# A change to a kernel

A Trainium2 kernel in raw Bass. Each change is traced through the code before it is run; then its result is given, and at the end why.

## The inputs

From the reference program:

~~~python
D_MODEL = 1024
BATCH = 1
SEQ = 512
DEPTH = 1
GMLP_WIDTH = 512
GMLP_GROUPS = 8
GMLP_HEAD = GMLP_WIDTH // GMLP_GROUPS
CHUNK = 128
S5_WIDTH = 256
S5_GROUP_CH = 16
S5_GROUPS = S5_WIDTH // S5_GROUP_CH
S5_STATE = 64
P_TOTAL = 2 * GMLP_WIDTH + S5_WIDTH + 2 * D_MODEL
N_EXPERTS = 16
CAPACITY_FACTOR = 2
EXPERT_FF = 2048
EPS = 1e-6
D_MIX = D_MODEL
D_LRU = D_MIX // 2
LRU_HEADS = 8
LRU_HEAD_DIM = D_LRU // LRU_HEADS
LRU_CONV = 4
LRU_C = 8.0
D_RET = D_MIX - D_LRU
RET_HEADS = 4
RET_HEAD_DIM = D_RET // RET_HEADS
RET_CHUNK = 128
ROPE_BASE = 10000.0
D_IN = 2 * D_LRU + 4 * D_RET
SPLITS = (D_LRU, 2 * D_LRU, 2 * D_LRU + D_RET, 2 * D_LRU + 2 * D_RET, 2 * D_LRU + 3 * D_RET)
D_FF = 3 * D_MODEL
FFN_CONV = 3
NORM_EPS = 1e-6
_drawn_inputs = setup_inputs
def setup_inputs(seed=0):
    out = dict(first_inputs(seed))
    for name, value in second_inputs(seed + 1).items():
        if name != "x":
            out[name + "_2"] = value
    return out
def setup_inputs(seed=0):
    import zlib
    import numpy as np
    out = dict(_drawn_inputs(seed))
    spreads = {}
    factors = {'b_gate': 5.367,
     'gmlp_ln_g': 4.205,
     'gmlp_ln_b': 3.741,
     's5_lam_re': 64.0,
     's5_b_re': 2.79,
     's5_b_im': 2.812,
     's5_c_im': 2.756,
     's5_b_glu': 8.0,
     'norm2_g': 2.862,
     'lru_gate_a_b_2': 29.639,
     'lru_gate_x_b_2': 8.0,
     'ret_norm_gain_2': 3.051,
     'ffn_conv_b_2': 4.537,
     'lru_norm_gain_2': 2.677}
    for name, (base, spread) in spreads.items():
        noise = np.random.default_rng([zlib.crc32(name.encode()), seed]).standard_normal(out[name].shape)
        drawn = base * np.exp(spread * noise) if base else spread * noise
        out[name] = __import__('jax').numpy.asarray(drawn.astype(out[name].dtype))
    for name, factor in factors.items():
        out[name] = (out[name] * factor).astype(out[name].dtype)
    return out
~~~

## The kernel

This version passes the check below. Parts that the changes do not touch are left out, as marked.

~~~python
import math
from contextlib import ExitStack
import concourse.bass as bass
import concourse.mybir as mybir
import numpy as np
from concourse.alu_op_type import AluOpType as ALU
F32 = mybir.dt.float32
F32R = mybir.dt.float32r
U32 = mybir.dt.uint32
ACT = mybir.ActivationFunctionType
AX = mybir.AxisListType
P = 128
SEQ, D = 512, 1024
NT, KD = SEQ // P, D // P
# ... lines 15 to 19 left out
NE, CAP, FF = 16, 64, 2048
# ... lines 21 to 38 left out
def constants():
# ... lines 40 to 47 left out
    for e in range(NE):
        c[e, C_MSK + e * CAP:C_MSK + (e + 1) * CAP] = 1.0
# ... lines 50 to 97 left out
class Chain:
    def __init__(self, eng, sem):
        self.eng, self.sem, self.n, self.base = eng, sem, 0, None
# ... lines 101 to 106 left out
    def after(self, n):
# ... lines 108 to 121 left out
def second_chunks(w):
# ... lines 123 to 127 left out
    for k in range(2):
        second += [half[k] for half in halves]
# ... lines 130 to 135 left out
def build(nc, w, out):
    ctx = ExitStack()
    with ctx:
        BASE = 16512
        def at(name, shape, dt, off):
            return nc.alloc_sbuf_tensor_at(name, shape, dt, offset=BASE + int(off * 1024))
        sems, chains = {}, {}
        def sem(name):
            if name not in sems:
                sems[name] = ctx.enter_context(nc.semaphore(name))
            return sems[name]
# ... lines 147 to 150 left out
        xh = at("xh", [P, KD, SEQ], F32R, 64)
        xl = at("xl", [P, KD, SEQ], F32R, 80)
# ... lines 153 to 156 left out
        B = 102
        xt = at("xt", [P, KD, SEQ], F32, B + 89)
# ... lines 159 to 185 left out
        T2 = at("T2", [P, 2, SG, NB], F32, B + 8)
        Sn = at("Sn", [P, 2, SG, NB], F32, B + 8)
        WT = at("WT", [P, 2, SG, NB], F32, B + 76)
        RD = at("RD", [P, SG, NB], F32, B + 84)
        DS = at("DS", [P, 2, SG, NB], F32, B + 92)
        ga = [at(f"ga{h}", [P, 4, SEQ], F32, B + (44, 60)[h]) for h in range(2)]
        gb = [at(f"gb{h}", [P, 4, SEQ], F32, B + (52, 76)[h]) for h in range(2)]
        uT = at("uT", [P, 4, SEQ], F32, B + 68)
        ztmp = at("ztmp", [P, 4, SEQ], F32, B)
        bah = at("bah", [P, 4, SEQ], F32R, B + 36)
        bal = at("bal", [P, 4, SEQ], F32R, B + 84)
        yblk = at("yblk", [P, BL, P], F32, B + 92)
        ytok = at("ytok", [P, NT, SW], F32, 16)
        yT = at("yT", [P, 2, SEQ], F32, B + 68)
        sg = at("sg", [P, 2, SEQ], F32, B + 72)
        bbh = at("bbh", [P, 2, SEQ], F32R, B + 92)
        bbl = at("bbl", [P, 2, SEQ], F32R, B + 96)
        htk = at("htk", [P, NT, D], F32, B + 73)
        wr = at("wr", [P, KD, NE], F32, B + 32)
        wrg = at("wrg", [P, KD, 32], F32, B + 32.5)
        s1 = at("s1", [P, NT, P], F32, B + 34)
        sqx = at("sqx", [P, KD, SEQ], F32, B + 57)
        part = at("part", [P, P], F32, B + 51)
        cst2 = at("cst2", [P, NCONST - NSMALL], F32, B + 38)
        iota = cst2[:, C_IOTA - NSMALL:C_IOTA - NSMALL + SEQ]
        msk = cst2[0:NE, C_MSK - NSMALL:C_MSK - NSMALL + NE * CAP]
        lgw = at("lg", [P, NT, 32], F32, B + 44)
        lg = lgw[:, :, 0:NE]
        st = at("st", [P, 4, NT], F32, B + 44.5)
        rtk = st[:, 3, :]
# ... lines 216 to 224 stand in the diff
        ivc = at("ivc", [P, 2, NE], F32, B + 55.5)
        cur = at("cur", [P, 2, 2], F32, B + 55.75)
        xe = at("xe", [P, KD, P], F32, B + 61)
        hid = at("hid", [P, 1024], F32, B + 65)
        hidT = at("hidT", [P, KD, P], F32, B + 69)
        yy = at("yy", [P, D], F32, B + 45)
        t1 = at("t1", [P, SEQ], F32, B + 49)
        xd = [at(f"xd{j}", [P, 2 * XCH], F32, (0, 32, 102, 64)[j]) for j in range(NXD)]
        xs = [xd[j // 2][:, XCH * (j % 2):XCH * (j % 2) + XCH] for j in range(NXS)]
        x67 = at("x67", [P, 2, XCH], F32, 64)
        xq3 = at("xq3", [P, XCH], F32, B + 73)
        last_home = (xs[4], xs[5], x67[:, :, XCH // 2:], xq3[:])
        kr = at("kr", [P, RH, SEQ], F32, B)
        v2 = at("v2", [P, NT, RH * HD], F32, B + 8)
        gl = at("gl", [P, 4, SEQ], F32, B + 16)
        rl = at("rl", [P, SEQ], F32, B + 16)
        r12 = at("r12", [P, SEQ], F32, B + 24)
        r1 = at("r1", [P, SEQ], F32, B + 28)
        sw = [at(f"sw{j}", [P, 1280], F32, B + (40, 26)[j]) for j in range(2)]
        sel = at("sel", [P, RH, P], F32, B + 46)
        sqs = at("sqs", [P, KD, SEQ], F32, B + 57)
        pick2 = at("pick2", [P, P], F32, B + 32)
        yyh = at("yyh", [P, D], F32R, B + 8)
        yyl = at("yyl", [P, D], F32R, B + 12)
        t1r = at("t1r", [P, SEQ], F32R, B + 53)
        qr = at("qr", [P, RH, SEQ], F32, B + 32)
        qs = at("qs", [P, RH, SEQ], F32, B + 40)
        lx = at("lx", [P, 4, SEQ], F32, B + 48)
        aA = at("aA", [P, 4, SEQ], F32, B + 48)
        ml = at("ml", [P, 4, SEQ], F32R, B + 48)
# ... lines 255 to 279 left out
        ps = ctx.enter_context(nc.psum_tensor("ps", [P, 8, 512], F32))
        PP, QQ = 0, 4
        ident = cst[:, C_ID:C_ID + P]
# ... lines 283 to 326 left out
        def make_hi(act, n, i=None, size=CH):
# ... lines 328 to 333 left out
            act.activation(hi[slot][:, 0:size], raw[:, raw_slot(n), 0:size], ACT.Copy).then_inc(sem("hi_done"), 1)
        def make_lo(dve, n, i=None, size=CH):
# ... lines 336 to 341 left out
            dve.tensor_tensor(lo[slot][:, 0:size], raw[:, raw_slot(n), 0:size], hi[slot][:, 0:size].bitcast(F32),
                              ALU.subtract).then_inc(sem("lo_done"), 1)
        def dense(pe, bank, n0, ktiles, ah, al, token_major, nn=512, i=None, between=None):
# ... lines 345 to 372 left out
        def chunk_mms(pe, n, bank, k0, nk, ah, al, token_major=False, opens=True, closes=True, by_tile=None, each=None,
                      after={}, lo_behind=False):
            slot = ring(n)[0]
            def one(part, m, kk):
# ... lines 377 to 384 left out
                for q, (l, r) in enumerate(ops):
                    mm = pe.matmul(ps[:, bank + m, :], l, r, start=(opens and kk == 0 and part == 0 and q == 0),
                                   stop=(closes and part == 1 and kk == nk - 1))
                return mm
            pe.wait_ge(sem("hi_done"), n + 1)
            if lo_behind:
                for part in range(2):
                    if part == 1:
                        pe.wait_ge(sem("lo_done"), n + 1)
                    for kk in range(nk):
# ... lines 395 to 398 left out
                        if (part, kk) in after:
                            after[part, kk]()
            elif by_tile:
                pe.wait_ge(sem("lo_done"), n + 1)
                for kk in range(nk):
# ... lines 404 to 407 left out
                    if kk in after:
                        after[kk]()
            elif each:
                pe.wait_ge(sem("lo_done"), n + 1)
                for m in range(4):
# ... lines 413 to 417 left out
                    if m in after:
                        after[m]()
            else:
                for part in range(2):
                    if part == 1:
                        pe.wait_ge(sem("lo_done"), n + 1)
                    for m in range(4):
                        for kk in range(nk):
                            mm = one(part, m, kk)
                        if (part, m) in after:
                            after[part, m]()
# ... lines 429 to 437 left out
        def norm_sums(pe, i, bank, tiles=range(KD)):
# ... lines 439 to 450 left out
        def strip(bank, t, c=0):
# ... lines 452 to 505 left out
        def first_pe(pe):
            def tables(q):
# ... lines 508 to 511 left out
                for r in range(2):
                    for g in range(GQ):
                        mm = pe.transpose(ps[:, PP + r, g * P:(g + 1) * P],
                                          V[q % 2][:, r, g].rearrange("p t h -> p (t h)"), ident)
# ... lines 516 to 530 left out
            for k in range(KD):
# ... lines 532 to 535 left out
                for m in range(4):
                    o = ps[:, PP + m, 0:SW]
                    wh, wl = hi[0][:, k * SW:(k + 1) * SW], lo[0][:, k * SW:(k + 1) * SW]
                    ah, al = xh[:, k, m * P:(m + 1) * P], xl[:, k, m * P:(m + 1) * P]
# ... lines 540 to 545 left out
            def spread_first():
                pe.wait_ge(sem("rb_done"), 1)
                strip_spread(pe, rs[0], PP, SW)
                pe.transpose(ps[:, PP, SW + P:SW + 2 * P], rs[0], ident).then_inc(sem("rt_ps"), 1)
            chunk_mms(pe, 1, QQ, 0, 4, xh, xl, True, closes=False,
                      after={(0, 1): spread_first, (0, 2): lambda: pe.wait_ge(sem("nrm_rms"), 1)})
            chunk_mms(pe, 2, QQ, 4, 4, xh, xl, True, opens=False)
            tables(0)
            chunk_mms(pe, 3, QQ, 0, 4, xh, xl, closes=False, after=taken_up_to(pe, 0))
            pe.wait_ge(sem("sblkg_done"), 1)
            pe.wait_ge(sem("hs_done"), 1)
            for g in range(SG):
                mm = pe.transpose(ps[:, PP + 2 + g // 8, (g % 8) * NB:(g % 8 + 1) * NB],
                                  sblkg[:, g * P:(g + 1) * P], ident[0:NB, 0:NB])
            mm.then_inc(sem("u_ps"), 1)
            tables(1)
            chunk_mms(pe, 4, QQ, 4, 4, xh, xl, opens=False)
            tables(2)
            chunk_mms(pe, 5, QQ, 0, 4, xh, xl, closes=False, after=taken_up_to(pe, 4))
            tables(3)
            chunk_mms(pe, 6, QQ, 4, 4, xh, xl, opens=False)
# ... lines 567 to 575 left out
            chunk_mms(pe, 7, QQ, 0, 4, xh, xl, closes=False, after=taken_up_to(pe, 8))
            chunk_mms(pe, 8, QQ, 4, 4, xh, xl, opens=False)
            chunk_mms(pe, 9, QQ, 0, 4, xh, xl, closes=False, after=taken_up_to(pe, 12))
            chunk_mms(pe, 10, QQ, 4, 4, xh, xl, opens=False)
# ... lines 580 to 602 left out
            chunk_mms(pe, 11, QQ, 0, 4, xh, xl, closes=False, after=taken_up_to(pe, 16))
            pe.wait_ge(sem("z_taken"), 4)
            pe.wait_ge(sem("blk_in"), 16 * (NT + 2 * NT))
            for c in range(2):
                for t in range(NT):
                    mm = pe.transpose(ps[:, PP + c, t * P:(t + 1) * P], ytok[:, t, c * P:(c + 1) * P], ident)
# ... lines 609 to 617 left out
            chunk_mms(pe, 12, QQ, 4, 4, xh, xl, opens=False, after={(0, 0): glu})
            pe.wait_ge(sem("sg_done"), 2)
            pe.wait_ge(sem("ba_done"), 4)
            chunk_mms(pe, 13, PP, 0, 4, bah, bal)
            pe.wait_ge(sem("bb_done"), 2)
            chunk_mms(pe, 14, QQ, 0, 2, bbh, bbl, after=taken_up_to(pe, 20))
            pe.wait_ge(sem("mrg_a"), 4)
            chunk_mms(pe, 15, PP, 0, 4, bah, bal)
            pe.wait_ge(sem("mrg_b"), 4)
            chunk_mms(pe, 16, QQ, 0, 2, bbh, bbl)
            pe.wait_ge(sem("mrg_a"), 8)
            pe.wait_ge(sem("part_lo"), 4)
            chunk_mms(pe, 17, PP, 0, 4, xh, xl, closes=False)
            chunk_mms(pe, 18, PP, 4, 4, xh, xl, opens=False, by_tile=("part_lo", 5))
            pe.wait_ge(sem("mrg_b"), 8)
        def first_act(act, a):
            act.wait_ge(sem("prm_in"), 16)
            a(TY[:, 2, :], prm[:, P_DT:P_DT + SG], ACT.Exp).then_inc(sem("exp_done"), 1)
            def x_hi(tiles):
                for k in tiles:
                    act.wait_ge(sem(f"x_in{min(k // 2, 2)}"), 16)
                    a(xh[:, k, :], xin[:, k, :], ACT.Copy, scale=gains[:, 0, k:k + 1]).then_inc(sem("xh_done"), 1)
            def half_hi(j, name):
                h = slice(j * CH // 2, (j + 1) * CH // 2)
                a(hi[0][:, h], raw[:, 0, h], ACT.Copy).then_inc(sem(name), 1)
# ... lines 643 to 659 left out
            a(rtok, ps[:, PP, SW + P:SW + 2 * P:32], ACT.Copy).then_inc(sem("rt_done"), 1)
            a(rb[:].rearrange("p (t c) -> p t c", t=NT), ps[:, PP:PP + NT, SW:SW + P], ACT.Copy).then_inc(sem("spr_out"), 1)
            act.wait_ge(sem("rt_done"), 1)
            for t in range(NT):
                a(stok[:, t, :], ps[:, PP + t, 0:SW], ACT.Copy, scale=rtok[:, t:t + 1]).then_inc(sem("s_tok"), 1)
# ... lines 665 to 668 left out
            def take_tables(q):
                act.wait_ge(sem("v_ps"), q + 1)
                for r in range(2):
                    a(VT[:, r, GQ * q:GQ * q + GQ, :], ps[:, PP + r, :].rearrange("p (g m) -> p g m", g=GQ), ACT.Copy) \
                        .then_inc(sem("vt_done"), 1)
                act.wait_ge(sem("h_ps"), q + 1)
                a(HS[:, q, :], ps[:, PP + 2 + q % 2, 0:15 * SH], ACT.Copy).then_inc(sem("hs_done"), 1)
# ... lines 676 to 678 left out
            a(sblkg[:].rearrange("b (g t h) -> b g t h", g=SG, t=BL),
              sblk[:].rearrange("b (t g h) -> b g t h", t=BL, g=SG), ACT.Copy).then_inc(sem("sblkg_done"), 1)
            act.wait_ge(sem("u_ps"), 1)
            for j in range(2):
                a(U[:, 8 * j:8 * j + 8, :].rearrange("p g b -> p (g b)"), ps[:, PP + 2 + j, :], ACT.Copy) \
# ... lines 684 to 686 left out
            def gate(dst, half, second, name, first):
                for m in range(4):
                    act.wait_ge(sem("qq_taken"), first + m + 1)
                    c = P_BG + 8 * second + 4 * half + m
# ... lines 691 to 701 left out
            for r in range(2):
                for j in range(2):
                    dps = ps[:, PP + 2 * r + j, :].rearrange("p (g b) -> p g b", b=NB)
                    a(DS[0:64, r, 8 * j:8 * j + 8, :], dps[0:64], ACT.Copy).then_inc(sem("ds_done"), 1)
                    a(DS[64:P, r, 8 * j:8 * j + 8, :], dps[64:P, :, ::-1], ACT.Copy).then_inc(sem("ds_done"), 1)
# ... lines 707 to 710 left out
            for r in range(2):
                a(Sn[0:64, r], DS[0:64, r], ACT.Copy).then_inc(sem("sn_done"), 1)
                a(Sn[64:P, r], DS[64:P, r, :, ::-1], ACT.Copy).then_inc(sem("sn_done"), 1)
# ... lines 714 to 722 left out
            for j, m in enumerate(ZQ):
                act.wait_ge(sem("uz_done"), j + 1)
                a(bah[:, m, :], uT[:, m, :], ACT.Copy).then_inc(sem("part_hi"), 1)
# ... lines 726 to 730 left out
            for m in range(2):
                a(bbh[:, m, :], sg[:, m, :], ACT.Copy).then_inc(sem("part_hi"), 1)
# ... lines 733 to 736 left out
            def merged(h):
                for m in range(4 * h, 4 * h + 4):
                    act.wait_ge(sem("mg_done"), m + 1)
                    a(xh[:, m, :], ga[h][:, m % 4, :], ACT.Copy).then_inc(sem("mh_hi"), 1)
# ... lines 741 to 745 left out
        def first_dve(dve, L):
            tt, ts, stt = dve.tensor_tensor, dve.tensor_scalar, dve.scalar_tensor_tensor
            def cmul(o, x, y, t, conj=False, minus=False):
# ... lines 749 to 752 left out
                tt(o[0], o[0], t[0], ALU.add if conj else ALU.subtract)
                if minus:
                    L(stt(o[1], o[1], -1.0, t[1], ALU.mult, ALU.subtract))
                else:
                    L(tt(o[1], o[1], t[1], ALU.subtract if conj else ALU.add))
# ... lines 758 to 768 left out
            L(ts(y(5), y(4), 1.0 / (2 * math.pi), MAGIC, ALU.mult, ALU.add))
            L(ts(y(5), y(5), MAGIC, None, ALU.subtract))
            L(stt(y(6), y(5), -TWO_PI_HI, y(4), ALU.mult, ALU.add))
            L(stt(y(6), y(5), -TWO_PI_LO, y(6), ALU.mult, ALU.add))
            L(ts(y(6), y(6), 3.1415925, -3.1415925, ALU.min, ALU.max))
            L(stt(y(7), y(6), -1.0, y(6), ALU.mult, ALU.max))
            ts(y(7), y(7), -1.0, HALF_PI, ALU.mult, ALU.add).then_inc(sem("set_done"), 1)
            def rest(k):
                dve.wait_ge(sem("xh_done"), k + 1)
                stt(xl[:, k, :], xin[:, k, :], gains[:, 0, k:k + 1], xh[:, k, :].bitcast(F32), ALU.mult, ALU.subtract) \
                    .then_inc(sem("xl_done"), 1)
            def half_lo(j, name):
                h = slice(j * CH // 2, (j + 1) * CH // 2)
                tt(lo[0][:, h], raw[:, 0, h], hi[0][:, h].bitcast(F32), ALU.subtract).then_inc(sem(name), 1)
# ... lines 783 to 796 left out
            L(ts(y(16), y(12), 1.0, None, ALU.subtract))
# ... lines 798 to 873 left out
            for t in range(NT):
                L(ts(vg[:, t, :], vg[:, t, :], sm[:, 140 + 2 * t:141 + 2 * t], sm[:, 132 + t:133 + t],
                     ALU.subtract, ALU.mult))
# ... lines 877 to 928 left out
            for j, m in enumerate(ZQ):
                dve.wait_ge(sem("part_hi"), j + 1)
                tt(bal[:, m, :], uT[:, m, :], bah[:, m, :].bitcast(F32), ALU.subtract).then_inc(sem("ba_done"), 1)
# ... lines 932 to 941 left out
            for m in range(2):
                dve.wait_ge(sem("part_hi"), 4 + m + 1)
                tt(bbl[:, m, :], sg[:, m, :], bbh[:, m, :].bitcast(F32), ALU.subtract).then_inc(sem("bb_done"), 1)
# ... lines 945 to 951 left out
            def merged(h):
                for m in range(4):
                    dve.wait_ge(sem("mrg_b"), 4 * h + m + 1)
                    tt(ga[h][:, m, :], ga[h][:, m, :], gb[h][:, m, :], ALU.add).then_inc(sem("mg_done"), 1)
                for m in range(4):
                    dve.wait_ge(sem("mh_hi"), 4 * h + m + 1)
                    tt(xl[:, 4 * h + m, :], ga[h][:, m, :], xh[:, 4 * h + m, :].bitcast(F32), ALU.subtract) \
                        .then_inc(sem("part_lo"), 1)
            merge(0, ga, PP, 14, "mrg_a", "ga_done")
            make_lo(dve, 15)
            merge(0, gb, QQ, 15, "mrg_b", "gb_done")
            make_lo(dve, 16)
            merged(0)
            merge(1, ga, PP, 16, "mrg_a", "ga_done")
            make_lo(dve, 17)
            merge(1, gb, QQ, 17, "mrg_b", "gb_done")
            merged(1)
            make_lo(dve, 18)
            make_lo(dve, 19)
            dve.memset(wrg[:], 0.0)
            dve.wait_ge(sem("wr_in"), 32)
            L(dve.memset(lgw[:], 0.0))
            tt(wrg[:, :, 0:NE], wr[:], gains[:, 1, :].unsqueeze(2).to_broadcast([P, KD, NE]), ALU.mult) \
                .then_inc(sem("wrg_done"), 1)
            dve.wait_ge(sem("pe_used"), 19)
            dve.wait_ge(sem("x2_in"), 16)
            for m in range(4):
                tt(xt[:, m, :], xt[:, m, :], ps[:, PP + m, :], ALU.add).then_inc(sem("x1_done"), 1)
            make_lo(dve, 20)
            for m in range(4):
                if m < 3:
                    dve.wait_ge(sem("x4_ps"), m + 1)
# ... lines 984 to 999 stand in the diff
                for t in range(NT):
                    pe.matmul(strip(LB, t), wrg[:, k, :], xt[:, k, t * P:(t + 1) * P], start=(k == 0), stop=False)
                pe.wait_ge(sem("nrm_sq"), KD + k + 1)
                for t in range(NT):
# ... lines 1004 to 1021 stand in the diff
            logits(7)
            pe.wait_ge(sem("part_done"), 1)
# ... lines 1024 to 1039 stand in the diff
            pe.wait_ge(sem("idm_done"), 2)
            for r in range(2):
                mm = pe.transpose(ps[:, TB + 2, r * NE:(r + 1) * NE], iv2[:, r, :], ident[0:NE, 0:NE])
            mm.then_inc(sem("ivT_ps"), 1)
            keep_busy(1, P)
            pe.wait_ge(sem("hth_done"), 2 * NT)
        def rest_of_indices(pe):
            pe.wait_ge(sem("idm_done"), 3)
            pe.wait_ge(sem("sil_done"), 2)
            for h in range(2):
                mm = pe.matmul(ps[:, GB + h, :], ones[0:NE, :], idm[:, 8 * h:8 * h + 8, :].rearrange("e a b -> e (a b)"),
                               start=True, stop=True)
            mm.then_inc(sem("idb_ps"), 1)
        YLAST = 4 * (NE // 2 - 1) + 3
        def last_bank(q):
            return (YB, TB + 2)[q % 2]
        def scatter_bank(m):
            return (TB + m % 2, YB, TB)[max(m - 5, 0)]
        def last_scatter(pe, q):
            if q == 0:
                pe.wait_ge(sem("t1_done"), NE // 2 + 1)
            pe.wait_ge(sem("part_lo"), KD + q + 1)
            for m in (2 * q, 2 * q + 1):
                if m >= 2:
                    pe.wait_ge(sem("sc_taken"), KD * (NE // 2) + min(m, 6))
                pe.matmul(ps[:, scatter_bank(m), :], yyh[:, m * P:(m + 1) * P], t1r[:], start=True, stop=False)
                pe.matmul(ps[:, scatter_bank(m), :], yyl[:, m * P:(m + 1) * P], t1r[:], start=False, stop=True) \
                    .then_inc(sem("sc_ps"), 1)
        def experts_pe(pe):
            gather(pe, 0, True)
            gather(pe, 1)
            gather(pe, 2)
            pe.sem_inc(sem("sc_ps"), KD)
            def pair(i, first=False, last=False):
                for u in range(2):
                    def up(j, bank):
                        n = 2 * (j % 4) + j // 4 if first and u == 0 else 12 * u + j
                        if last and u == 1 and j >= 4:
                            half_arrived(pe, n)
                        else:
                            x_arrived(pe, n, i)
                        for kk in range(2):
                            k = 2 * (j % 4) + kk
                            for b in range(2):
                                for half in range(2):
                                    f = FF * kk + 1024 * half + 512 * b
                                    mm = pe.matmul(ps[64 * half:64 * half + 64, bank + b, :],
                                                   xe[:, k, CAP * u:CAP * (u + 1)], xs[n % NXS][:, f:f + 512],
                                                   start=(k == 0), stop=(k == 7))
                        mm.then_inc(sem("xs_used"), 1)
                    def down(c):
                        n = 12 * u + 8 + c
                        half = c // 2
                        x_arrived(pe, n, i)
                        for kk in range(4):
                            for nn in range(2):
                                mm = pe.matmul(ps[64 * nn:64 * nn + 64, YB, :],
                                               hidT[:, 4 * (c % 2) + kk, CAP * half:CAP * (half + 1)],
# ... lines 1098 to 1103 left out
                        pe.wait_ge(sem("idm_done"), 4)
# ... lines 1105 to 1126 left out
                    for b in range(2):
                        if by_banks:
                            pe.wait_ge(sem("hid_done"), i * 4 + (2 * u + b + 1))
                        for q in range(4):
                            turn = hid[:, 512 * b + q:512 * b + q + 509:4] if by_banks else hid[:, 4 * b + q:4 * b + q + 1017:8]
                            mm = pe.transpose(ps[:, TB + b, q * P:(q + 1) * P], turn, ident)
# ... lines 1133 to 1141 left out
                        if u == 1 and 1 <= c < 3 and not last:
                            if c == 1:
                                pe.wait_ge(sem("s1_done"), i * NT + 2 * NT)
                            for k in range(4 * c - 4, 4 * c):
                                if c == 2 and k % 2 == 0:
                                    pe.wait_ge(sem("xe_done"), i * 4 + (k // 2 + 3))
                                gather(pe, k)
            def down_by_columns(i):
                pe.wait_ge(sem("hidT_done"), i * 4 + 4)
                for q in range(4):
                    q_arrived(pe, q)
                    if q >= 2:
                        pe.wait_ge(sem("yy_done"), YLAST + 2 * (q - 1))
                    home = last_home[q]
                    for c in range(4):
                        for kk in range(4):
                            f = 256 * (4 * c + kk)
                            for nn in range(2):
                                wv = home[:, f // 2048, f % 2048 + 128 * nn:f % 2048 + 128 * nn + 128] if q == 2 else \
                                    home[:, f + 128 * nn:f + 128 * nn + 128]
                                mm = pe.matmul(ps[64 * nn:64 * nn + 64, last_bank(q), 0:P],
                                               hidT[:, 4 * (c % 2) + kk, CAP * (c // 2):CAP * (c // 2 + 1)], wv,
                                               start=(c == 0 and kk == 0), stop=(c == 3 and kk == 3))
                    mm.then_inc(sem("xs_used"), 1)
                    if q:
                        last_scatter(pe, q - 1)
            pair(0, first=True)
            with pe.Fori(0, NE // 2 - 2) as i:
                pair(i + 1)
            pair(NE // 2 - 1, last=True)
        def experts_act(act, a):
# ... lines 1173 to 1195 stand in the diff
                    last = a(xe[:, k, :], ps[:, TB + q % 2, (k % 2) * P:(k % 2 + 1) * P], ACT.Copy,
                             scale=prm[:, P_GX + k:P_GX + k + 1])
                last.then_inc(sem("xe_done"), 1)
            for q in range(4):
                take_xe(q, q + 1)
            def pair(i, last=False, first=False):
                for u in range(2):
                    act.wait_ge(sem("xs_used"), 7 if first and u == 0 else i * 24 + (12 * u + 4))
                    for b in range(2):
                        a(hid[:, 512 * b:512 * b + 512], ps[:, GB + b, :], ACT.Silu).then_inc(sem("sil_done"), 1)
                    for b in range(2):
                        act.wait_ge(sem("hdT_ps"), i * 4 + (2 * u + b + 1))
                        a(hidT[:, 4 * b:4 * b + 4, :].rearrange("p k c -> p (k c)"), ps[:, TB + b, :], ACT.Copy) \
                            .then_inc(sem("hidT_done"), 1)
                    if u == 1 and not last:
                        for q in range(4):
                            take_xe(q, i * 4 + (q + 5))
                    if u == 1 and last:
                        for q in range(4):
                            act.wait_ge(sem("xs_used"), NX - 3 + q)
                            for nn in range(2):
                                o = 64 * nn
                                a(yy[64:P, 256 * q + 128 * nn:256 * q + 128 * nn + 128], ps[o:o + 64, last_bank(q), 0:P], ACT.Copy,
                                  scale=cur[o:o + 64, 1, 1:2]).then_inc(sem("yy_done"), 1)
                            act.wait_ge(sem("yy_done"), YLAST + 2 * (q + 1))
                            a(yyh[:, 256 * q:256 * q + 256], yy[:, 256 * q:256 * q + 256], ACT.Copy).then_inc(sem("part_hi"), 1)
                            if 1 <= q < 3:
                                new_tile(act, 2 * q - 2)
                                new_tile(act, 2 * q - 1)
                        break
                    act.wait_ge(sem("cur_done"), i + 1)
                    act.wait_ge(sem("xs_used"), i * 24 + (12 * u + 12))
                    for h in range(2):
                        o = 64 * h
                        a(yy[64 * u:64 * u + 64, 512 * h:512 * h + 512], ps[o:o + 64, YB, :], ACT.Copy,
                          scale=cur[o:o + 64, u, 1:2]).then_inc(sem("yy_done"), 1)
            pair(0, first=True)
            with act.Fori(0, NE // 2 - 2) as i:
                pair(i + 1)
            pair(NE // 2 - 1, True)
        def experts_dve(dve, L):
            tt, ts = dve.tensor_tensor, dve.tensor_scalar
            dve.sem_inc(sem("sc_taken"), KD + 1)
            for name in ("yy_done", "t1_done"):
                dve.sem_inc(sem(name), 1)
            dve.wait_ge(sem("lg_ps"), 1)
            dve.tensor_copy(part[:], ps[:, LB, 0:P]).then_inc(sem("part_done"), 1)
            dve.wait_ge(sem("lg_ps"), 2)
            raw_lg = ps[:, SB, 0:P].rearrange("p (t e) -> p t e", t=NT)[:, :, 0:NE]
            L(dve.tensor_reduce(st[:, 0, :], raw_lg, AX.X, ALU.max))
            L(tt(lg, raw_lg, st[:, 0, :].unsqueeze(2).to_broadcast([P, NT, NE]), ALU.subtract))
            dve.wait_ge(sem("rt_done"), 2)
            L(dve.reciprocal(rtk, rtk))
            tt(lg, lg, rtk.unsqueeze(2).to_broadcast([P, NT, NE]), ALU.mult).then_inc(sem("lgm_done"), 1)
            dve.wait_ge(sem("lge_done"), 1)
            L(dve.tensor_reduce(st[:, 1, :], lg, AX.X, ALU.add))
            L(dve.reciprocal(st[:, 2, :], st[:, 1, :]))
            tt(lg, lg, st[:, 2, :].unsqueeze(2).to_broadcast([P, NT, NE]), ALU.mult).then_inc(sem("pr_done"), 1)
            dve.wait_ge(sem("lg_ps"), 3)
            L(dve.tensor_copy(sc[0][:], ps[0:48, SB, 0:SEQ // 2]))
            for r in range(CAP // 8):
                src, dst = sc[r % 2], sc[(r + 1) % 2]
                o = slice(8 * r, 8 * r + 8)
                L(dve.max(top[:, o], src[:]))
                find = dve.max_index(idx[:, o], top[:, o], src[:])
# ... lines 1261 to 1277 stand in the diff
            def one_hot(src):
                for t in range(NT):
                    ts(s1[:, t, :], src, cst[:, C_TOK + t:C_TOK + t + 1], rtk[:, t:t + 1], ALU.is_equal, ALU.mult) \
                        .then_inc(sem("s1_done"), 1)
            dve.wait_ge(sem("idb_ps"), 1)
            one_hot(ps[:, IB, 0:P])
            tt(idm[:, 2:NE, :], blocks[:, 2:NE, :], wide.to_broadcast([NE, NE - 2, CAP]), ALU.mult).then_inc(sem("idm_done"), 1)
            dve.memset(idxb[:, NE * CAP:], 0.0)
            dve.wait_ge(sem("ivT_ps"), 1)
            dve.tensor_copy(ivc[:].rearrange("p r e -> p (r e)"), ps[:, TB + 2, 0:2 * NE])
            def take_scattered(m, turn):
                dve.wait_ge(sem("sc_ps"), turn)
                tt(xt[:, m, :], xt[:, m, :], ps[:, TB + m % 3, :], ALU.add).then_inc(sem("sc_taken"), 1)
            final, first2 = gains[:, 2, :], gains[:, 3, :]
            tt(gxx, final, first2, ALU.mult)
            L(tt(gss, final, final, ALU.mult))
            L(ts(gss, gss, EPS, None, ALU.add))
            second = cst[:, C_Q + 1:C_Q + 2]
            dve.tensor_copy(pick2[:], second.to_broadcast([P, P]))
            ts(sm[:, 2:3], second, -EPS, EPS, ALU.mult, ALU.add)
            L(ts(sm[:, 3:4], second, EPS * EPS, None, ALU.mult))
            tt(sm[:, 2:3], sm[:, 2:3], sm[:, 3:4], ALU.add)
            L(dve.memset(wrg[:], 0.0))
            dve.memset(wrg[:, :, 0:1], 1.0)
            dve.tensor_copy(wrg[:, :, 1:2], gss.unsqueeze(2)).then_inc(sem("gss_done"), 1)
            def next_pair(i):
                dve.wait_ge(sem("gx_ps"), i * 4 + 4)
                one_hot(idxb[:, bass.ds(i * (2 * CAP) + 2 * CAP, 2 * CAP)])
            def pair(i, first=False, last=False):
                if not first and not last:
                    next_pair(i)
# ... lines 1309 to 1316 left out
                for u in range(2):
                    o = slice(CAP * u, CAP * (u + 1))
                    last_one = ts((t1r if last else t1)[o, :], iota[o, :], cur[o, u, 0:1], None, ALU.is_equal)
                last_one.then_inc(sem("t1_done"), 1)
                for u in range(2):
# ... lines 1322 to 1326 left out
                    if first and u == 0:
                        dve.wait_ge(sem("idb_ps"), 2)
                        dve.tensor_copy(idxb[:, 0:NE * CAP], ps[:, GB:GB + 2, :].rearrange("p a b -> p (a b)")) \
                            .then_inc(sem("idm_done"), 1)
                        dve.wait_ge(sem("idm_done"), 4)
# ... lines 1332 to 1337 left out
            def new_rest(m):
                dve.wait_ge(sem("xh_done"), KD + m + 1)
                stt(xl[:, m, :], xt[:, m, :], gxx[:, m:m + 1], xh[:, m, :].bitcast(F32), ALU.mult, ALU.subtract) \
                    .then_inc(sem("xl_done"), 1)
            def add_last(m):
                dve.wait_ge(sem("sc_ps"), KD * (NE // 2) + m + 1)
                tt(xt[:, m, :], xt[:, m, :], ps[:, scatter_bank(m), :], ALU.add).then_inc(sem("sc_taken"), 1)
            def yy_rest(q):
                dve.wait_ge(sem("part_hi"), 6 + q + 1)
                o = slice(256 * q, 256 * q + 256)
                tt(yyl[:, o], yy[:, o], yyh[:, o].bitcast(F32), ALU.subtract).then_inc(sem("part_lo"), 1)
# ... lines 1349 to 1371 left out
        def new_tile(act, m):
            act.wait_ge(sem("sc_taken"), SCS - KD + m + 1)
            act.activation(xh[:, m, :], xt[:, m, :], ACT.Copy, scale=gxx[:, m:m + 1]).then_inc(sem("xh_done"), 1)
            act.activation(sqs[:, m, :], xt[:, m, :], ACT.Square).then_inc(sem("nrm_sq"), 2)
        def second_pe(pe):
            chunk_mms(pe, N2, PP, 0, 4, xh, xl, closes=False, by_tile=("xl_done", KD + 1), lo_behind=True,
                      after={(0, 0): lambda: last_scatter(pe, 3)})
# ... lines 1379 to 1385 left out
            def spread_two():
# ... lines 1387 to 1391 left out
                pe.transpose(ps[:, QQ + 1, 0:P], rs[0], ident).then_inc(sem("rt_ps"), 1)
            chunk_mms(pe, N2 + 1, PP, 4, 4, xh, xl, opens=False, by_tile=("xl_done", KD + 5), after={1: spread_two})
            pe.wait_ge(sem("rms_step"), 3)
            pe.wait_ge(sem("rt_done"), 3)
            chunk_mms(pe, N2 + 2, QQ, 0, 4, xh, xl, True, closes=False)
            chunk_mms(pe, N2 + 3, QQ, 4, 4, xh, xl, True, opens=False)
# ... lines 1398 to 1406 left out
            dense(pe, PP, N2 + 4, KD, xh, xl, False)
            pe.wait_ge(sem("lgate_done"), 8)
            dense(pe, QQ, N2 + 6, KD, xh, xl, False)
# ... lines 1410 to 1460 left out
            chunk_mms(pe, N2 + 8, PP, 0, 4, xh, xl, closes=False)
            pe.wait_ge(sem("rot_done"), 2)
            scores(0)
            chunk_mms(pe, N2 + 9, PP, 4, 4, xh, xl, opens=False,
                      after={(0, 1): second_scores, (0, 3): second_values})
            pe.wait_ge(sem("o_done"), 2)
            chunk_mms(pe, N2 + 10, QQ, 0, 4, xh, xl, closes=False,
                      after={(0, 1): third_scores, (0, 3): fourth_scores, (1, 3): lru_sum})
            chunk_mms(pe, N2 + 11, QQ, 4, 4, xh, xl, opens=False,
                      after={(0, 0): head_vars, (0, 1): spread_lru, (0, 3): spread_heads})
            pe.wait_ge(sem("yn_done"), RH)
            chunk_mms(pe, N2 + 12, PP, 0, 4, mh, ml, closes=False, by_tile=("mix_lo", 1))
            pe.wait_ge(sem("gs_done"), 5)
            chunk_mms(pe, N2 + 13, QQ, 0, 4, mh, ml, closes=False)
            pe.wait_ge(sem("mix_lo"), KD)
            chunk_mms(pe, N2 + 14, PP, 4, 4, xh, xl, opens=False)
            chunk_mms(pe, N2 + 15, QQ, 4, 4, xh, xl, opens=False)
            pe.wait_ge(sem("x3_done"), 4)
            chunk_mms(pe, NFFN, PP, 0, 4, xh, xl, closes=False, by_tile=("xl_done", 2 * KD + 1))
# ... lines 1480 to 1484 left out
            chunk_mms(pe, NFFN + 1, PP, 4, 4, xh, xl, opens=False, by_tile=("xl_done", 2 * KD + 5), after={1: spread_fourth})
            pe.wait_ge(sem("spr_out"), 3)
            for h in range(2):
                chunk_mms(pe, NFFN + 2 + h, QQ, 4 * h, 4, xh, xl, opens=(h == 0), closes=(h == 1))
            def part(n, i, j):
                pe.wait_ge(sem("fy_done"), lin(j, i, 2, -1))
                pe.wait_ge(sem("dn_taken"), lin(j, i, 2, -1))
                dense(pe, PP, n, KD, xh, xl, False, i=i)
                pe.wait_ge(sem("fy_done"), lin(j, i, 2, 0))
                pe.wait_ge(sem("dn_taken"), lin(j, i, 2, 0))
                dense(pe, QQ, n + 2, KD, xh, xl, False, i=i)
            def way_down(n, i, j, jd, opens=True, closes=True):
# ... lines 1497 to 1507 left out
            def turned(k):
                pe.wait_ge(sem("xg_done"), k + 1)
                for t in range(NT):
                    mm = pe.transpose(ps[:, PP + k, t * P:(t + 1) * P], xg[:, k, t * P:(t + 1) * P], ident)
                mm.then_inc(sem("xT_ps"), 1)
# ... lines 1513 to 1517 left out
            def first_turned():
                for k in range(4):
                    turned(k)
            def first_sums():
# ... lines 1522 to 1524 left out
                turned(4)
                turned(5)
            for jd in (j - 1, j):
                pe.wait_ge(sem("act_lo"), jd + 1)
                for half in range(2):
                    pe.wait_ge(sem("fy_done"), 2 * j + half + 1)
                    n = NFFN + 32 + 2 * (jd - j + 1) + half
                    if jd == j and half:
                        chunk_mms(pe, n, QQ, 0, 4, aH[jd % 2], aL[jd % 2], opens=False, each="x4_ps",
                                  after={1: first_turned, 2: first_sums})
                    else:
                        chunk_mms(pe, n, (PP, QQ)[half], 0, 4, aH[jd % 2], aL[jd % 2], opens=(jd < j), closes=(jd == j))
            turned(6)
            pe.wait_ge(sem("acc_done"), 2)
            token_sums(1, 4)
            turned(7)
# ... lines 1541 to 1551 left out
        def second_act(act, a):
# ... lines 1553 to 1565 left out
            for j, dst in ((1, r12), (0, r1)):
                a(dst[:].rearrange("p (t c) -> p t c", t=NT), ps[:, QQ:QQ + 4, 256 + P * j:256 + P * (j + 1)], ACT.Copy) \
                    .then_inc(sem("rms_step"), 1)
            a(rtok, ps[:, QQ + 1, 1:P:32], ACT.Copy).then_inc(sem("rt_done"), 1)
# ... lines 1570 to 1577 left out
            for t in range(NT):
                a(v2[:, t, :], ps[:, QQ + t, :], ACT.Copy, scale=rtok[:, t:t + 1]).then_inc(sem("v2_done"), 1)
# ... lines 1580 to 1598 left out
            def swap(bank):
                for o, f in ((0, 64), (64, 0)):
                    a(qs[o:o + 64], ps[f:f + 64, bank:bank + 4, :], ACT.Copy).then_inc(sem("swap_done"), 1)
# ... lines 1602 to 1610 left out
            def take_o(h):
                act.wait_ge(sem("av_ps"), h + 1)
                a(qr[:, h, :], ps[:, VB[h], :], ACT.Copy).then_inc(sem("o_done"), 1)
# ... lines 1614 to 1632 left out
            a(rl[:].rearrange("p (t c) -> p t c", t=NT), ps[:, 0:NT, 2 * P:3 * P], ACT.Copy).then_inc(sem("spr_out"), 1)
            for m in range(4):
                act.wait_ge(sem("mix_done"), m + 1)
                a(mh[:, m, :], rA[:, m, :], ACT.Copy).then_inc(sem("mix_hi"), 1)
# ... lines 1637 to 1640 left out
            for h in range(RH):
                act.wait_ge(sem("mix_done"), 5 + h)
                a(xh[:, 4 + h, :], qr[:, h, :], ACT.Copy).then_inc(sem("mix_hi"), 1)
# ... lines 1644 to 1646 left out
            def new_tiles(tiles):
                for m in tiles:
                    act.wait_ge(sem("x3_done"), m + 1)
                    a(xh[:, m, :], xt[:, m, :], ACT.Copy, scale=gains[:, 4, m:m + 1]).then_inc(sem("xh_done"), 1)
                    a(sq2[:, m, :], xt[:, m, :], ACT.Square).then_inc(sem("nrm_sq"), 1)
# ... lines 1652 to 1658 left out
            a(r4[:].rearrange("p (t c) -> p t c", t=NT), ps[:, QQ:QQ + NT, P:2 * P], ACT.Copy).then_inc(sem("spr_out"), 1)
            def part(n, i, j, down=True):
# ... lines 1661 to 1679 left out
                a(aH[p][:], ca[:], ACT.Copy).then_inc(sem("act_hi"), 1)
# ... lines 1681 to 1687 left out
            norm_squares(act, 5, xt, lambda k: ("x3_done", KD + k + 1), range(4))
            for k in range(4):
                act.wait_ge(sem("xT_ps"), k + 1)
                a(xo[:, :, k * P:(k + 1) * P], ps[:, PP + k, :].rearrange("p (t d) -> p t d", t=NT), ACT.Copy) \
                    .then_inc(sem("xo_done"), 1)
            norm_squares(act, 5, xt, lambda k: ("x3_done", KD + k + 1), range(4, KD))
# ... lines 1694 to 1697 left out
            for t in range(NT):
                a(xo[:, t, 0:512], xo[:, t, 0:512], ACT.Copy, scale=rtok[:, t:t + 1]).then_inc(sem("xo_done"), 1)
        def second_dve(dve, L):
            tt, ts, stt = dve.tensor_tensor, dve.tensor_scalar, dve.scalar_tensor_tensor
            dve.memset(bd[:], 0.0).then_inc(sem("bd_zero"), 1)
            lam = prm[:, P_LAM:P_LAM + 4]
            ts(lz(6), lam, -1.0, 0.0, ALU.mult, ALU.max)
# ... lines 1705 to 1707 left out
            ts(lz(2), lz(1), 1.0, None, ALU.add).then_inc(sem("lam_step"), 1)
            dve.wait_ge(sem("lam_step"), 3)
            L(ts(lz(7), lz(2), 1.0, None, ALU.subtract))
            L(ts(lz(8), lz(7), 0.0, None, ALU.is_equal))
# ... lines 1712 to 1718 left out
            ts(lz(4), lz(9), 8.0, None, ALU.mult)
            ts(lz(5), lz(9), -8.0, None, ALU.mult).then_inc(sem("lam_step"), 1)
# ... lines 1721 to 1741 left out
            for k in range(KD):
                last = stt(xt[:, k, :], xt[:, k, :], gains[:, 2, k:k + 1], r1[:], ALU.mult, ALU.mult)
# ... lines 1744 to 1747 left out
            L(ts(vmean, vmean, 1.0 / HD, None, ALU.mult))
            tt(heads, heads, vmean.unsqueeze(2).to_broadcast([P, 16, HD]), ALU.subtract).then_inc(sem("vc_done"), 1)
# ... lines 1750 to 1818 left out
            for m in range(4):
                dve.wait_ge(sem("mix_hi"), m + 1)
                tt(ml[:, m, :], rA[:, m, :], mh[:, m, :].bitcast(F32), ALU.subtract).then_inc(sem("mix_lo"), 1)
# ... lines 1822 to 1825 left out
            for h in range(RH + 1):
# ... lines 1827 to 1830 left out
                if h:
                    dve.wait_ge(sem("mix_hi"), 4 + h)
                    tt(xl[:, 3 + h, :], qr[:, h - 1, :], xh[:, 3 + h, :].bitcast(F32), ALU.subtract) \
# ... lines 1834 to 1837 left out
            def add(bank, half, name, every):
                for m in range(4):
                    last = tt(xt[:, 4 * half + m, :], xt[:, 4 * half + m, :], ps[:, bank + m, :], ALU.add)
# ... lines 1841 to 1844 left out
            def new_rest(tiles):
                for m in tiles:
                    dve.wait_ge(sem("xh_done"), 2 * KD + m + 1)
                    stt(xl[:, m, :], xt[:, m, :], gains[:, 4, m:m + 1], xh[:, m, :].bitcast(F32), ALU.mult, ALU.subtract) \
# ... lines 1849 to 1861 left out
            def part(n, i, j, down=True, adds=True):
# ... lines 1863 to 1895 left out
                tt(aL[p][:], ca[:], aH[p][:].bitcast(F32), ALU.subtract).then_inc(sem("act_lo"), 1)
# ... lines 1897 to 1909 left out
            def gained(k):
                dve.wait_ge(sem("x3_done"), KD + k + 1)
                ts(xg[:, k, :], xt[:, k, :], gains[:, 5, k:k + 1], None, ALU.mult).then_inc(sem("xg_done"), 1)
# ... lines 1913 to 1920 left out
            for m in range(4):
# ... lines 1922 to 1925 left out
                tt(xt[:, 4 + m, :], xt[:, 4 + m, :], ps[:, QQ + m, :], ALU.add).then_inc(sem("x3_done"), 1)
# ... lines 1927 to 1935 left out
            for t in range(NT):
                ts(xo[:, t, 512:D].rearrange("p (m d) -> p m d", m=4), ps[:, QQ:QQ + 4, t * P:(t + 1) * P],
# ... lines 1938 to 1975 left out
        def _(sp):
# ... lines 1977 to 2037 left out
            d(xt[:], w["x_t"]).then_inc(sem("x2_in"), 16)
# ... lines 2039 to 2079 left out
        def _(dve):
# ... lines 2081 to 2083 left out
            tt, ts, stt = dve.tensor_tensor, dve.tensor_scalar, dve.scalar_tensor_tensor
# ... lines 2085 to 2102 left out
~~~

## The check

Each version is built for the chip and then run in the instruction-level simulator with its race detector on. The run must end, and the outputs must be finite and agree with the reference within bounds. A version can fail by a data race, a semaphore race, a deadlock, NaN or inf, wrong values, a read of memory that it has not written, or a refusal by the build. The simulator fills memory that was never written with NaN and refuses most reads of bytes that still belong to an earlier tile.

## Change 1, to the kernel above

~~~diff
--- before.py
+++ after.py
@@ -216,9 +216,9 @@
         sc = [at(f"sc{j}", [48, SEQ // 2], F32, B + 45 + j) for j in range(2)]
         top = at("top", [48, CAP], F32, B + 47)
         idx = at("idx", [48, CAP], U32, B + 47.25)
-        other = at("other", [NE, 2, CAP], F32, B + 47.5)
+        other = at("other", [NE, CAP], F32, B + 47.5)
         mine = at("mine", [NE, CAP], F32, B + 48)
-        pick_a = at("pick_a", [NE, CAP], F32, B + 48.25)
+        pick_a = at("pick_a", [NE, CAP], U32, B + 48.25)
         iv2 = at("iv2", [NE, 2, P], F32, B + 49)
         idm = at("idm", [NE, NE, CAP], F32, B + 51)
         idxb = at("idxb", [P, (NE + 2) * CAP], F32, B + 56)
@@ -984,16 +984,17 @@
                 else:
                     dve.wait_ge(sem("pe_used"), NFIRST)
                 tt(xt[:, 4 + m, :], xt[:, 4 + m, :], ps[:, QQ + m, :], ALU.add).then_inc(sem("x1_done"), 1)
-        LB, SB, HB, IB = 0, 1, (2, 3), 4
+        LB, SB, HB, IB = 0, 1, (2, 3, 5, 7), 4
         def routing_pe(pe):
             def keep_busy(n, c):
                 for _ in range(n):
                     pe.matmul(ps[:, TB + 1, 0:c], ident, cst[:, 0:c], start=True, stop=True)
             def turned(t, half):
-                if half or t >= 2:
-                    pe.wait_ge(sem("hth_done"), 4 * half + t - 1)
+                n = NT * half + t
+                if n >= len(HB):
+                    pe.wait_ge(sem("hth_done"), n - len(HB) + 1)
                 for k in range(4):
-                    mm = pe.transpose(ps[:, HB[t % 2], k * P:(k + 1) * P], xt[:, 4 * half + k, t * P:(t + 1) * P], ident)
+                    mm = pe.transpose(ps[:, HB[n % len(HB)], k * P:(k + 1) * P], xt[:, 4 * half + k, t * P:(t + 1) * P], ident)
                 mm.then_inc(sem("hT_ps"), 1)
             def logits(k):
                 pe.wait_ge(sem("x1_done"), k + 1)
@@ -1004,18 +1005,11 @@
                     mm = pe.matmul(strip(LB, t), hot[:, 0:32], sqx[:, k, t * P:(t + 1) * P], start=False, stop=(k == KD - 1))
                 if k == KD - 1:
                     mm.then_inc(sem("lg_ps"), 1)
-            def first_turned():
-                pe.wait_ge(sem("x1_done"), 4)
-                turned(0, 0)
-                turned(1, 0)
-            def last_turned():
-                turned(2, 0)
-                turned(3, 0)
             def first_logits():
                 pe.wait_ge(sem("wrg_done"), 1)
                 for k in range(4):
                     logits(k)
-            chunk_mms(pe, 19, QQ, 0, 4, xh, xl, closes=False, after={(0, 1): first_turned, (1, 1): last_turned})
+            chunk_mms(pe, 19, QQ, 0, 4, xh, xl, closes=False)
             chunk_mms(pe, 20, QQ, 4, 4, xh, xl, opens=False, each="x4_ps",
                       after={0: first_logits, 1: lambda: logits(4), 2: lambda: logits(5)})
             logits(6)
@@ -1024,16 +1018,16 @@
             for bank in (SB, LB):
                 mm = pe.transpose(ps[:, bank, 0:P], part[:], ident)
             mm.then_inc(sem("lg_ps"), 1)
-            turned(0, 1)
-            turned(1, 1)
+            for t in range(NT):
+                turned(t, 0)
             pe.wait_ge(sem("pr_done"), 1)
             for t in range(NT):
                 o = 32 * (t // 2)
                 mm = pe.matmul(ps[o:o + 32, SB, (t % 2) * P:(t % 2 + 1) * P], lgw[:, t, :], ident, start=True, stop=True)
             mm.then_inc(sem("lg_ps"), 1)
-            turned(2, 1)
-            turned(3, 1)
-            keep_busy(26, 2 * P)
+            for t in range(NT):
+                turned(t, 1)
+            keep_busy(18, 2 * P)
             pe.wait_ge(sem("idm_done"), 1)
             pe.matmul(ps[:, IB, 0:P], ones[0:NE, :], idm[:, 0:2, :].rearrange("e a b -> e (a b)"), start=True, stop=True) \
                 .then_inc(sem("idb_ps"), 1)
@@ -1173,23 +1167,22 @@
             def take_turned(t, half):
                 act.wait_ge(sem("hT_ps"), 4 * half + t + 1)
                 a(htk[:, t, 512 * half:512 * half + 512].rearrange("p (k m) -> p k m", k=4),
-                  ps[:, HB[t % 2], :].rearrange("p (m k) -> p k m", k=4), ACT.Copy).then_inc(sem("hth_done"), 1)
+                  ps[:, HB[(4 * half + t) % len(HB)], :].rearrange("p (m k) -> p k m", k=4), ACT.Copy).then_inc(sem("hth_done"), 1)
             def square(k):
                 act.wait_ge(sem("x1_done"), k + 1)
                 a(sqx[:, k, :], xt[:, k, :], ACT.Square).then_inc(sem("nrm_sq"), 1)
             for k in range(4):
                 square(k)
             make_hi(act, 20)
-            for t in range(NT):
-                take_turned(t, 0)
             for k in range(4, KD):
                 square(k)
             act.wait_ge(sem("lg_ps"), 2)
             a(rtk, ps[:, LB, NE:P:32], ACT.Sqrt, scale=1.0 / D, bias=eps).then_inc(sem("rt_done"), 1)
             act.wait_ge(sem("lgm_done"), 1)
             a(lg, lg, ACT.Exp).then_inc(sem("lge_done"), 1)
-            for t in range(NT):
-                take_turned(t, 1)
+            for half in range(2):
+                for t in range(NT):
+                    take_turned(t, half)
             def take_xe(q, turn):
                 act.wait_ge(sem("gx_ps"), turn)
                 for k in (2 * q, 2 * q + 1):
@@ -1261,17 +1254,15 @@
                 if r < CAP // 8 - 1:
                     L(dve.match_replace(dst[:], top[:, o], src[:], -1.0))
             L(find)
-            ts(other[:, 0, :], idx[32:32 + NE, ::-1], float(SEQ // 2), None, ALU.add)
+            dve.tensor_copy(other[:], top[32:32 + NE, ::-1])
             dve.tensor_copy(mine[:], idx[0:NE])
-            L(dve.tensor_copy(other[:, 1, :], top[32:32 + NE, ::-1]))
-            tt(mine[:], mine[:], other[:, 0, :], ALU.subtract)
-            L(tt(pick_a[:], top[0:NE], other[:, 1, :], ALU.is_ge))
-            L(tt(mine[:], mine[:], pick_a[:], ALU.mult))
-            L(tt(iv2[:, 0, 0:CAP], mine[:], other[:, 0, :], ALU.add))
+            L(ts(iv2[:, 0, 0:CAP], idx[32:32 + NE, ::-1], float(SEQ // 2), None, ALU.add))
+            L(tt(pick_a[:], top[0:NE], other[:], ALU.is_ge))
+            L(dve.copy_predicated(iv2[:, 0, 0:CAP], pick_a[:], mine[:]))
             blocks = msk.rearrange("e (a b) -> e a b", a=NE)
             wide = iv2[:, 0, 0:CAP].unsqueeze(1)
             tt(idm[:, 0:2, :], blocks[:, 0:2, :], wide.to_broadcast([NE, 2, CAP]), ALU.mult).then_inc(sem("idm_done"), 1)
-            L(tt(iv2[:, 1, 0:CAP], top[0:NE], other[:, 1, :], ALU.max))
+            L(tt(iv2[:, 1, 0:CAP], top[0:NE], other[:], ALU.max))
             for r in range(2):
                 last = dve.tensor_copy(iv2[:, r, CAP:P], iv2[:, r, 0:CAP])
             last.then_inc(sem("idm_done"), 1)
~~~

### Trace

1. Hunks in order.
- Buffers: `other` shrinks from [NE,2,CAP] to [NE,CAP] at B+47.5; `pick_a` becomes U32 at B+48.25.
- `HB` goes from (2, 3) to (2, 3, 5, 7); `turned` uses n = 4*half + t, bank `HB[n % 4]`, and waits on `hth_done`.
- `first_turned`/`last_turned` are removed from `chunk_mms` 19.
- `turned(t, 0)` is issued after the `lg_ps` 2 transposes, `turned(t, 1)` after `lg_ps` 3, and `keep_busy` drops from 26 to 18.
- ACT: `take_turned` takes the new banks, and all eight calls come after the Exp that increments `lge_done`.
- DVE: the merge of the two top lists uses `copy_predicated` into `iv2[:, 0, 0:CAP]`.

2. Buffers. A [16,64] F32 tile is 256 bytes per partition, so `other` covers B+47.5 to 47.75, `mine` B+48 to 48.25, `pick_a` B+48.25 to 48.5 and `iv2` B+49 to 50. U32 has the same size as F32, so no overlap arises.

3. DVE merge. Is any operand read before it is written? `other` gets `top[32:48, ::-1]` and `mine` gets `idx[0:NE]`. `L(ts(iv2[:, 0, 0:CAP], ...))` then follows on the same queue, as the third instruction. `is_ge` reads `top[0:NE]` and `other`, with at least one chained instruction in between. `copy_predicated` comes after `L(tt(pick_a...))`, and its mask is a 4-byte integer holding 0 or 1.
Both tensor inputs of `is_ge` start at partition 0, since the copy moved partition 32 down to 0. The Trainium skill's VectorE page warns about two SBUF inputs that start in different quadrants; that form does not appear here.
Arithmetic: the old form gave (mine - other)*pick + other. The new one starts from idx + 256 and overwrites with `mine` where pick is 1, which is the same value. The later `ALU.max` still reads `other`, which nothing has overwritten. This closes.

4. Does the new order deadlock? PE issues n = 0..3 with no wait, since n < 4, so `hT_ps` reaches 4. It then waits `pr_done` 1. ACT waits `lg_ps` 2, which PE incremented before `turned(0, 0)`, then `lgm_done`, and runs Exp. DVE then raises `pr_done`. ACT goes on to take n = 0..3. PE's n = 4 waits `hth_done` 1, n = 5 waits 2 and n = 7 waits 4. ACT's wait is 4*half + t + 1, so the last one is `hT_ps` 8. No cycle exists.

5. Are banks 2, 3, 5 and 7 free when `turned(t, 0)` starts? `logits(7)` waits `x1_done` 8. By then DVE has read PP+0..3 and QQ+0..3, so banks 2, 3, 5 and 7 have been drained. Reuse within the rotation: n = 4 on bank 2 waits for the read of n = 0, and n = 7 on bank 7 waits for the read of n = 3. This closes. `xt` has also been fully added to by then, and both halves are read before any scatter is added.

6. Other writers of banks 5 and 7. `keep_busy` writes `ps[:, TB + 1, ...]` and the index transposes write `ps[:, TB + 2, r * NE:(r + 1) * NE]`. The line that sets `TB` is left out, but printed uses bound it.
TB+2 must be at most 7, so TB is at most 5. In the passing version `keep_busy(26, 2 * P)` runs directly after `turned(3, 1)` while ACT may still read bank 2 or 3, so TB+1 is neither of those. DVE copies `ps[0:48, SB, ...]` during the same burst, so TB+1 is not 1. `keep_busy(1, P)` comes while DVE may be reading `ps[:, IB, 0:P]`, bank 4, in `one_hot`, so TB+1 is not 4. What remains is TB+1 = 5 or 6, that is TB = 4 or 5. The new `HB` leaves out 4 and 6, which fits TB = 5.

7. Case TB = 5. `keep_busy` uses bank 6, which is not in `HB`. The `ivT` transposes write bank 7. The last `turned(3, 1)` is n = 7, `HB[3]` = 7, all 512 columns. ACT reads it with `ps[:, HB[(4 * half + t) % len(HB)], :]` and then raises `hth_done` to 8.
Does PE wait for that read before it writes TB+2? The PE order is: `turned(3, 1)` after `hth_done` 4; `keep_busy(18, 2 * P)`; wait `idm_done` 1; matmul to IB; wait `idm_done` 2; transposes into bank 7; `keep_busy(1, P)`; only then `pe.wait_ge(sem("hth_done"), 2 * NT)`. The wait for 8 comes after the write.

8. Could `idm_done` 2 carry the order indirectly? DVE raises it after the `iv2` copies. Before those it waits `lg_ps` 1, 2 and 3, `rt_done` 2 and `lge_done` 1. ACT raises `rt_done` and `lge_done` before its first `take_turned`, and PE raises `lg_ps` 3 before `turned(0, 1)`. None of these depends on ACT's read of n = 7. The only known floor is `hth_done` 4, from PE's own wait. So PE's write of columns 0..31 of bank 7 and ACT's read of the whole bank are unordered.
Eight rounds of max, max_index and match_replace probably make the write late in time, but duration is not a semaphore. The PSUM page of the Trainium skill asks for semaphore guarding by bank and quadrant between TensorE and ScalarE. In the old version HB was only 2 and 3, so the late `hth_done` wait did not matter to TB+2.

9. Case TB = 4. TB+1 is then 5, which is `HB[2]`. n = 6 (`turned(2, 1)`) sits in bank 5, and `keep_busy(18, 2 * P)` overwrites its columns 0..255 with no wait on `hth_done` 7. That is again an unordered PE write against an ACT read, and an earlier one. Both admissible values lead to the same kind of fault.

10. Remaining places. The gathers follow `hth_done` 8, so `htk` is complete before use and banks TB and TB+1 are clear of ACT reads. Moving the `htk` writes later only delays them. The `IB` matmul uses bank 4, outside `HB`. These close.

11. Weighing. The merge arithmetic, the waits inside the rotation and the semaphore counts hold. The fault is the widened bank list sharing a bank with TB+2 (or TB+1), while the wait for all eight ACT reads stays after that write. The missing order exists on every schedule; a checker that looked only at actual overlap in time might miss it. The forecast is a data race on PSUM between PE's `ivT` transposes and ACT's last `take_turned`.

Verdict before the run: it fails with a data race (chance of passing: 12 in 100).

### Result

The version failed with a data race.

~~~text
PsumBankConflict: PSUM bank conflict (core 0): PE WRITE(ps) and the earlier Activation READ(ps) both use PSUM bank 7, partitions 0-31, and nothing orders them: the earlier instruction is Activation instruction #135 and engine PE is only synchronized with Activation instructions through #131.
Prior Instruction I-5955 : ACT Activation wait:S[hT_ps]>=8 out=[dt.float32@htk_110_set+3584:[[4096, 128], [1, 512]]] in=[dt.float32@ps_set+3584:[[4096, 128], [1, 4], [4, 128]], 0, 1, 0] func=ActivationFunctionType.Copy  update:S[hth_done]++1
Current Instruction I-2294 :  PE Matmult wait:S[idm_done]>=2 out=[dt.float32@ps_set+3584:[[4096, 128], [1, 16]]] in=[dt.float32@cst_58_set:[[340, 16], [1, 16]], dt.float32@iv2_126_set:[[256, 16], [1, 128]]] start_tensor_calc=True stop_tensor_calc=True is_transpose=True tile_size=(32, 128) tile_position=(0, 0) 
~~~

## Trying a fix

Steps 7 and 8 found this fault. PE I-2294, waiting only for idm_done 2, writes TB + 2, which the message shows to be bank 7. Activation instruction #135, I-5955, is the read for n = 7, and PE is ordered only through #131, the n = 3 read behind hth_done 4.

~~~diff
--- before.py
+++ after.py
@@ -1033,9 +1033,9 @@
                 .then_inc(sem("idb_ps"), 1)
             pe.wait_ge(sem("idm_done"), 2)
+            pe.wait_ge(sem("hth_done"), 2 * NT)
             for r in range(2):
                 mm = pe.transpose(ps[:, TB + 2, r * NE:(r + 1) * NE], iv2[:, r, :], ident[0:NE, 0:NE])
             mm.then_inc(sem("ivT_ps"), 1)
             keep_busy(1, P)
-            pe.wait_ge(sem("hth_done"), 2 * NT)
         def rest_of_indices(pe):
             pe.wait_ge(sem("idm_done"), 3)
~~~

The wait for hth_done 8 now precedes the ivT transposes, so PE is ordered after every ACT read of the four banks. ACT needs only hT_ps 8, which PE has already raised, so no cycle forms. Bank 6, used by keep_busy, is outside HB, and the gathers still follow the wait. No count changes. The remaining risk is a second fault in the new copy_predicated merge or in left-out lines; it looks small. Chance of passing: 90 in 100.

The patched version passed the check.

The run confirms that ordering the `ivT` transposes after `hth_done` 8 removes the conflict, and that the merge and new order pass; the patched version was not run on a chip. The patch cures the fault and keeps the whole change. The wait is moved, not added, so what it gives up is the chance for the `ivT` transposes and `keep_busy(1, P)` to overlap the last takes.

## Why change 1 failed

The deciding rule: a PE write to a PSUM bank must be ordered, here by a semaphore wait, after another engine's earlier read of the same bank and quadrant, and a wait placed later on the same queue orders nothing before it. It comes from the message; the Trainium skill's PSUM page also asks for guarding by bank and quadrant.

Before the change, `HB` was (2, 3), so no turned tile used bank `TB + 2` and the late wait sufficed.

On a chip an overlap would raise `PSUM_COLLISION` or corrupt `htk`. The long DVE chain makes overlap unlikely (not run).

The trace in hindsight. The forecast of the trace was right. Steps 7 and 8 decided it, and both hold.

Step 6 bounded the left-out `TB` to 4 or 5 partly by inference from the passing version. The message settles it at 5, so step 9's case did not occur, and `keep_busy` on bank 6 is clear of `HB`. Step 3 rests on the left-out body of `Chain` for its ordering. The patched version keeps the merge and rotation and passes, which agrees with steps 3 to 5 in the simulator.

To carry over. When a rotation of PSUM banks is widened, list every other writer of each added bank and check that the write is ordered, by a semaphore wait that stands before it, after the last earlier read of that bank by another engine. A wait that stands only later on the same queue does not do this.
